# A change to a kernel

A Trainium2 kernel in Tile for eight cores. Each change is traced through the code before it is run; then its result is given, and at the end why.

## The inputs

From the reference program:

~~~python
D_MODEL = 1024
BATCH = 1
SEQ = 256
DEPTH = 2
GRID_W = 64
CTX_LEN = 256
NORM_EPS = 1e-6
N_MOD = 6
RET_HEADS = 4
RET_DK = 128
RET_DV = 256
RET_QK = RET_HEADS * RET_DK
RET_V = RET_HEADS * RET_DV
RET_CHUNK = 128
ROPE_BASE = 10000.0
CONV_W = 512
CONV_K = 3
POOL_WINDOWS = (2, 4, 8, 16)
POOL_GROUPS = 4
POOL_GDIM = 128
POOL_W = POOL_GROUPS * POOL_GDIM
N_BRANCH = 3
IN_SPLITS = (RET_QK, RET_QK, RET_V, RET_V, CONV_W, CONV_W, CONV_W, POOL_W, N_BRANCH * D_MODEL)
IN_WIDTH = 2 * RET_QK + 2 * RET_V + 3 * CONV_W + POOL_W + N_BRANCH * D_MODEL
N_GROUPS = 4
EXP_PER_GROUP = 4
N_EXPERTS = N_GROUPS * EXP_PER_GROUP
TOP_K_INNER = 2
D_FF_EXPERT = 512
kernel_name = 'hybrid_retention_conv_pool_hmoe_dit'
_drawn_inputs = setup_float32
def setup_float32(seed: int = 0) -> dict:
    key = jax.random.key(0)
    ks = jax.random.split(key, 26)
    f32 = jnp.float32
    def nrm(k, shape, scale):
        return jax.random.normal(k, shape, f32) * scale
    D = D_MODEL
    decay_base = jnp.log(2.0 ** jnp.arange(5, 5 + RET_HEADS, dtype=f32) - 1.0)
    return {
        'x': nrm(ks[0], (BATCH, SEQ, D), 1.0),
        'c': nrm(ks[1], (BATCH, D), 1.0),
        'ctx': nrm(ks[2], (BATCH, CTX_LEN, D), 1.0),
        'c_ctx': nrm(ks[3], (D,), 1.0),
        'w_ada': nrm(ks[4], (DEPTH, D, N_MOD * D), 0.5 * D ** -0.5),
        'b_ada': nrm(ks[5], (DEPTH, N_MOD * D), 0.02),
        'norm1': 1.0 + nrm(ks[6], (DEPTH, D), 0.05),
        'norm2': 1.0 + nrm(ks[7], (DEPTH, D), 0.05),
        'w_in': nrm(ks[8], (DEPTH, D, IN_WIDTH), D ** -0.5),
        'ret_decay': decay_base[None, None, :] + nrm(ks[9], (DEPTH, 2, RET_HEADS), 0.1),
        'conv_w': nrm(ks[10], (DEPTH, CONV_K, CONV_W), CONV_K ** -0.5),
        'pool_w': nrm(ks[11], (DEPTH, POOL_GROUPS, POOL_GDIM, POOL_GDIM), POOL_GDIM ** -0.5),
        'pool_scale': 1.0 + nrm(ks[12], (DEPTH, POOL_W), 0.1),
        'w_ret_out': nrm(ks[13], (DEPTH, RET_V, D), RET_V ** -0.5),
        'w_conv_out': nrm(ks[14], (DEPTH, CONV_W, D), CONV_W ** -0.5),
        'w_pool_out': nrm(ks[15], (DEPTH, POOL_W, D), POOL_W ** -0.5),
        'w_o': nrm(ks[16], (DEPTH, D, D), D ** -0.5),
        'w_rg': nrm(ks[17], (DEPTH, D, N_GROUPS), D ** -0.5),
        'b_rg': nrm(ks[18], (DEPTH, N_GROUPS), 0.01),
        'w_re': nrm(ks[19], (DEPTH, D, N_EXPERTS), D ** -0.5),
        'b_re': nrm(ks[20], (DEPTH, N_EXPERTS), 0.01),
        'w1': nrm(ks[21], (DEPTH, N_EXPERTS, D, D_FF_EXPERT), D ** -0.5),
        'w3': nrm(ks[22], (DEPTH, N_EXPERTS, D, D_FF_EXPERT), D ** -0.5),
        'w2': nrm(ks[23], (DEPTH, N_EXPERTS, D_FF_EXPERT, D), D_FF_EXPERT ** -0.5),
        'final_norm': 1.0 + nrm(ks[24], (D,), 0.05),
    }
def setup_float32(seed=0):
    import zlib
    import numpy as np
    out = dict(_drawn_inputs(seed))
    spreads = {}
    factors = {'b_rg': 7.793, 'b_re': 23.523}
    for name, (base, spread) in spreads.items():
        noise = np.random.default_rng([zlib.crc32(name.encode()), seed]).standard_normal(out[name].shape)
        drawn = base * np.exp(spread * noise) if base else spread * noise
        out[name] = jnp.asarray(drawn.astype(out[name].dtype))
    for name, factor in factors.items():
        out[name] = (out[name] * factor).astype(out[name].dtype)
    return out
def setup_inputs():
    return {k: jnp.asarray(v).astype(jnp.bfloat16) for k, v in setup_float32(0).items()}
~~~

## The kernel

This version passes the check below. Parts that the changes do not touch are left out, as marked.

~~~python
from contextlib import ExitStack
import ml_dtypes
import numpy as np
from concourse import mybir
import concourse.bass as bass
from concourse.kernels.custom_comms.mesh import tile_mesh_allgather_device, tile_mesh_alltoall_device
BF = mybir.dt.bfloat16
F32 = mybir.dt.float32
I32 = mybir.dt.int32
AF = mybir.ActivationFunctionType
ALU = mybir.AluOpType
AX = mybir.AxisListType
# ... lines 13 to 26 left out
def _tables():
# ... lines 28 to 31 left out
    col = np.tile(np.arange(64, dtype=np.float32), 4)
# ... lines 33 to 58 left out
def kernel(tc, ins, outs):
    nc = tc.nc
    V, S, P, T, SP = nc.vector, nc.scalar, nc.gpsimd, nc.tensor, nc.sync
    tab = {k: nc.inline_tensor(v, name="tab_" + k) for k, v in _tables().items()}
# ... lines 63 to 65 left out
    ctx = ExitStack()
    with ctx:
        cst = ctx.enter_context(tc.sbuf_pool(name="cst", bufs=1))
        wp = ctx.enter_context(tc.sbuf_pool(name="wp", bufs=1))
        hp = ctx.enter_context(tc.sbuf_pool(name="hp", bufs=1))
        sm = ctx.enter_context(tc.sbuf_pool(name="sm", bufs=2))
        ps = ctx.enter_context(tc.psum_pool(name="ps", bufs=6))
        pst = ctx.enter_context(tc.psum_pool(name="pst", bufs=2))
        stctx = ExitStack()
        act = stctx.enter_context(tc.sbuf_pool(name="setup", bufs=1))
        def PS(shape, dt=F32):
            return ps.tile(shape, dt, tag="ps", name="ps")
        def PT(shape, dt=BF):
            return pst.tile(shape, dt, tag="pt", name="pt")
        def gated(insts, on):
            for i in insts:
                tc.add_manual_dep(i.ins, on.ins.name, SYNC, reason="pace bulk loads")
        def paced(insts, depth=5):
            for a_, b_ in zip(insts, insts[depth:]):
                gated([b_], a_)
        rowsa = cst.tile([16, 128], BF, name="rowsa")
        rowsn = cst.tile([18, 128], BF, name="rowsn")
        rowsb = cst.tile([64, 128], BF, name="rowsb")
# ... lines 89 to 95 stand in the diff
            t, o = (rowsa, rowsn, rowsb)[late], r0[late]
            eng.dma_start(out=t[o:o + n, 0:w], in_=ap)
            loc[name] = (late, o)
            r0[late] += n
        rdec = cst.tile([128, 4], BF, name="rdec")
        S.dma_start(out=rdec[:], in_=ins["ret_decay"][:, :, :].flatten().unsqueeze(0).to_broadcast([128, 4]))
        rows("cc", S, ins["c_ctx"][:].rearrange("(k p) -> k p", p=128), 8, late=0)
        rows("c", S, ins["c"][0].rearrange("(k p) -> k p", p=128), 8, late=0)
        ident = cst.tile([128, 128], BF, name="ident")
        SP.dma_start(out=ident[:], in_=tab["identb"][:, :])
# ... lines 106 to 108 left out
        for t in range(4):
            src = ins["ctx"] if t < 2 else ins["x"]
            SP.dma_start(out=xin[:, t, :], in_=src[0, (t % 2) * 128:(t % 2) * 128 + 128, :])
            if t == 0:
                wA = SP.dma_start(out=wadaA[:], in_=ins["w_ada"][0, :, bass.ds(pid * 256, 256)].rearrange("(k p) n -> p k n", p=128))
                rows("b0a", SP, ins["b_ada"][0, bass.ds(pid * 256, 256)].rearrange("(k p) -> k p", p=128), 2, late=1)
        rows("psc", SP, ins["pool_scale"][:, :].rearrange("l (k p) -> (l k) p", p=128), 8)
        rows("fnorm", SP, ins["final_norm"][:].rearrange("(k p) -> k p", p=128), 8)
        rows("convw", SP, ins["conv_w"][:, :, :].rearrange("l k p -> (l k) p"), 6, 64)
        rows("norm2", SP, ins["norm2"][:, :].rearrange("l (k p) -> (l k) p", p=128), 16)
        rows("b0b", SP, ins["b_ada"][0, bass.ds(pid * 512 + 2048, 512)].rearrange("(k p) -> k p", p=128), 4)
        rows("b1", SP, ins["b_ada"][1, bass.ds(pid * 768, 768)].rearrange("(k p) -> k p", p=128), 6)
        T1 = act.tile([128, 640], I32, name="T1")
        T2 = act.tile([128, 640], I32, name="T2")
# ... lines 123 to 130 left out
        rope_t = cst.tile([128, 2, 256], F32, name="rope_t")
        cosb, sinb = rope_t[:, 0, :], rope_t[:, 1, :]
        pmb = cst.tile([128, 2, 256], BF, name="pmb")
        prb = cst.tile([128, 8], F32, name="prb")
        identf = cst.tile([128, 128], F32, name="identf")
        ui = cst.tile([128, 2, 128], BF, name="ui")
# ... lines 137 to 142 stand in the diff
            W = ins["w_in"][l]
            out = []
            def ld(col, off, n):
                out.append(SP.dma_start(out=win[:, :, col:col + n],
                                        in_=W[:, bass.ds(off, n)].rearrange("(k p) n -> p k n", p=128)))
# ... lines 148 to 150 left out
            if l == 0:
                out.append(SP.dma_start(out=rope_t[:], in_=tab["rope"][:, :, :]))
# ... lines 153 to 160 left out
            for b in range(3):
                ld(WC["gate"] + 128 * b, pid * 128 + 5120 + 1024 * b, 128)
            return win, out
        def load_out(l):
            L = {}
            out = []
            def t(nm, shape, src, sl=None):
                w = wp.tile(shape, BF, name=nm, tag=nm, bufs=1)
                out.append(SP.dma_start(out=w[:] if sl is None else w[sl], in_=src))
                L[nm] = w
            t("wcp", [128, 8, 128], ins["w_conv_out"][l].rearrange("(k p) n -> p k n", p=64), slice(0, 64))
            t("wpo", [128, 4, 128], ins["w_pool_out"][l].rearrange("(k p) n -> p k n", p=128))
            t("pw", [128, 4, 128], ins["pool_w"][l].rearrange("g c d -> c g d"))
            t("wr", [128, 8, 128], ins["w_ret_out"][l].rearrange("(k p) n -> p k n", p=128))
            t("wo", [128, 1024], ins["w_o"][l])
# ... lines 176 to 186 stand in the diff
                t = wp.tile([128, 4, 1024], BF, name="w2", tag="w2", bufs=2)
            else:
                t = wp.tile([128, 8, 512], BF, name=which, tag=which, bufs=2)
            i = SP.dma_start(out=t[:], in_=ins[which][l, e].rearrange("(k p) n -> p k n", p=128))
            return t, i
        win0, win0_i = load_win(0)
        bulk = win0_i[:]
        for t_, nm in ((prb, "pr"), (pmb, "pm"), (identf, "ident"), (ui, "ui")):
            src = tab[nm][bass.ds(pid, 1)] if nm in ("pr", "pm") else tab[nm]
            if nm in ("pr", "pm"):
                src = src.rearrange("o p k -> (o p) k" if nm == "pr" else "o p k t -> (o p) k t")
            else:
                src = src[:, :, :] if nm in ("rope", "ui") else src[:, :]
            i = SP.dma_start(out=t_[:], in_=src)
            bulk.append(i)
        wadaB = wp.tile([128, 8, 512], BF, name="wadaB", tag="w2", bufs=2)
        bulk.append(SP.dma_start(out=wadaB[:], in_=ins["w_ada"][0, :, bass.ds(pid * 512 + 2048, 512)].rearrange("(k p) n -> p k n", p=128)))
        L0, li = load_out(0)
        bulk += li
        xown = cst.tile([64, 1024], BF, name="xown")
        bulk.append(SP.dma_start(out=xown[0:32, :], in_=ins["ctx"][0, bass.ds(pid * 32, 32), :]))
        bulk.append(SP.dma_start(out=xown[32:64, :], in_=ins["x"][0, bass.ds(pid * 32, 32), :]))
        R0, li = load_router(0)
        bulk += li
# ... lines 211 to 224 stand in the diff
        T.transpose(colp[:], rowsa[:], ident[0:16, 0:16])
        msk = []
        for T_ in (T1, T2):
            m_ = act.tile([128, 640], BF, name="msk", bufs=2)
            msk_i = V.tensor_scalar(m_[:], T_[:], 0.0, KS, ALU.is_ge, ALU.mult)
            msk.append(m_)
        ccol = cst.tile([128, 16], F32, name="ccol")
        V.tensor_copy(ccol[:], colp[:])
        ccol = ccol[:]
        sc = cst.tile([128, 2, 8], BF, name="sc")
        thc = cst.tile([128, 16], F32, name="thc")
        th_i = S.activation(thc[:], ccol, AF.Tanh, scale=0.5)
        with tc.issue_after(msk_i.ins):
            V.scalar_tensor_tensor(sc[:].rearrange("p s k -> p (s k)"), thc[:], 1.0, ccol, ALU.add, ALU.mult)
        ssq = sm.tile([128, 5], F32, name="ssq0", bufs=1)
        sq_i = {}
        def square(E, t, c0, c1, slot, after):
            junk = act.tile([128, 1024], BF, name="junk", bufs=2)
            z = xin[:, t, c0:c1]
            with tc.issue_after(after.ins):
                if E is S:
                    sq_i[t] = S.activation(junk[:, c0:c1], z, AF.Square, accum_out=ssq[:, slot:slot + 1])
                else:
                    sq_i[t] = V.scalar_tensor_tensor(junk[:, c0:c1], z, 1.0, z, ALU.mult, ALU.mult, accum_out=ssq[:, slot:slot + 1])
# ... lines 249 to 260 left out
        D = []
# ... lines 262 to 292 left out
        def col(nm, o, n):
            late, b = loc[nm]
            return (cols if late == 2 else colsn)[:, b + o:b + o + n]
        def mod_part(w, nb, bias, nm, after=None, split=False):
# ... lines 297 to 313 left out
        def warm_up(count, after, src):
            wu = PS([128, 512], F32)
            with tc.issue_after(after.ins):
                for _ in range(count):
                    T.matmul(wu[:, 0:src.shape[-1]], ident[:], src, start=True, stop=True)
        mod_mm = [None]
        def scale_of(scv, nm, l, tag, after=None):
# ... lines 321 to 346 left out
        for k in range(8):
# ... lines 348 to 350 left out
            for s in range(2):
                dst = hT0[:, k, s * 256:(s + 1) * 256]
                src = tp[:, 2 * s:2 * s + 2].rearrange("p a b -> p (a b)")
# ... lines 354 to 367 left out
        xT = cst.tile([128, 8, 2, 32], F32, name="xT")
        def init_residual(pe, dve):
            for hf in range(2):
                xp = PT([128, 4, 64])
# ... lines 372 to 381 left out
        def mixer(l, hT, win, L, g1fn, prep, after_Y, after_send, at_start=None, mod0b=None):
            streams = [0, 1] if l == 0 else [1]
            ns = len(streams)
# ... lines 385 to 400 left out
            def rope(dst, src):
                t1 = act.tile([128, 256], F32, name="rp1", bufs=2)
                t2 = act.tile([128, 256], F32, name="rp2", bufs=2)
# ... lines 404 to 428 left out
            for kt in range(4):
                sp = PS([128, 512])
# ... lines 431 to 445 left out
            for t in ot:
# ... lines 447 to 449 left out
                ks = [0, 1] if t < 2 else [0, 1, 2, 3]
# ... lines 451 to 475 left out
            xp = PS([128, 512])
# ... lines 477 to 486 left out
            def fold(after_pe, after_dve, after_act):
# ... lines 488 to 497 left out
                dst = L["wcp"][64:128].rearrange("p (g h) n -> p h g n", h=2)
# ... lines 499 to 523 left out
            def norm(early_mm):
# ... lines 525 to 539 left out
                rs = sm.tile([128, nt], F32, name=f"hrs{l}", bufs=1)
# ... lines 541 to 582 left out
            for r in range(8):
                T.matmul(cp[:, 0:NQ], L["wcp"][0:64, r, :], YCA[0:64, r, :], start=(r == 0), stop=(r == 7))
                T.matmul(pp2[:, 0:NQ], L["wcp"][64:128, r, :], YCA[64:128, r, :], start=(r == 0), stop=(r == 7))
            m1 = act.tile([128, 512], F32, name="mg1", tag="f2a")
            m2_ = act.tile([128, 512], F32, name="mg2", tag="f2b")
            mT = g4[:, 3]
            V.scalar_tensor_tensor(m1[:, 0:NQ], gt[1][:, 0:NQ], 1.0, cp[:, 0:NQ], ALU.add, ALU.mult)
            V.scalar_tensor_tensor(m2_[:, 0:NQ], gt[2][:, 0:NQ], 1.0, pp2[:, 0:NQ], ALU.add, ALU.mult)
            V.tensor_tensor(m1[:, 0:NQ], m1[:, 0:NQ], m2_[:, 0:NQ], ALU.add)
            rp = PS([128, 512])
            for r in range(8):
                i = T.matmul(rp[:, 0:NQ], L["wr"][:, r, :], YRA[:, r, :], start=(r == 0), stop=(r == 7))
            prep_b = prep(last_mm[0], i, pwt_i[0], fold_i[0])
            for i in range(ns):
                z = slice(256 * i, 256 * i + 256)
                V.scalar_tensor_tensor(m2_[:, z], gt[0][:, z], 1.0, rp[:, z], ALU.add, ALU.mult)
                V.tensor_tensor(mT[:, z], m1[:, z], m2_[:, z], ALU.add)
            wo_mm = [None]
            def part(k):
                wop = PS([128, 512])
                for i in range(ns):
                    z = slice(256 * i, 256 * i + 256)
                    wo_mm[0] = T.matmul(wop[:, z], L["wo"][:, k * 128:(k + 1) * 128], mT[:, z], start=True, stop=True)
                return wop, wop[:, 0:NQ].rearrange("p (s r t) -> p r s t", s=ns, r=8), 0.5
            reduce_to_owners(part, l, ns, gate1, f"wo{l}", after_send,
                             lambda d: d.rearrange("p r (s t) -> p r s t", s=ns), sent=lambda: prep_b(wo_mm[0]))
# ... lines 609 to 614 stand in the diff
                    k = h * 4 + kk
# ... lines 616 to 624 stand in the diff
            if more is not None:
                sends = [fill(0), fill(1)]
                more(sends)
            recs = []
            for h in range(2):
                if more is None:
                    sends.append(fill(h))
                rec = act.tile([128, 8, 4 * n], BF, name=f"rec{nm}{h}", tag=f"rec{h}")
                tile_mesh_alltoall_device(tc, rec[:], sends[h][:].rearrange("p r k t -> p r (k t)"), replica_groups=G8,
# ... lines 634 to 639 stand in the diff
                first = None
                for r in range(8):
                    i = T.matmul(rp[:, 0:4 * n], ident[:], rec[:, r, :], start=(r == 0), stop=(r == 7))
# ... lines 643 to 706 stand in the diff
                with tc.issue_after(pe.ins):
                    z = natural(bb, n)
                S.copy(B2[:, 0:8 * n], z[:])
                warm_up(8, nat_mm[0], D[0][:, 0, :])
            return (wrf, bR, B2), finish
        def moe(l, a2, gate, prep, after_h, after_send):
            ns = 2 if l == 0 else 1
            n = ns * 32
            s0 = 2 - ns
            NT = 2 * ns
# ... lines 717 to 773 stand in the diff
            N2 = 2 * NT
            C = 128 if l == 0 else 96
# ... lines 776 to 796 stand in the diff
                      for e in range(2):
                          i = 2 * t + e
                          if val is None:
                              V.tensor_scalar(Pm[:, t, e, :], iota[:, 0:C], pos[:, i:i + 1], None, ALU.is_equal)
                          else:
                              V.tensor_scalar(Pm[:, t, e, :], iota[:, 0:C], pos[:, i:i + 1], val[:, i:i + 1], ALU.is_equal, ALU.mult)
                return Pm
            hs_i = [None, None]
            def gather(Pm, hstag):
                hs = act.tile([128, 8, 2 * C], BF, name="hs", tag=hstag)
                gps = [PS([128, 2, 2 * C]) for _ in range(4)]
                for t, k in ((t, 2 * i + j) for i in range(4) for t in range(NT) for j in range(2)):
                        T.matmul(gps[k // 2][:, k % 2, :], HN[:, k * 128 // F, t, k * 128 % F:k * 128 % F + 128], Pm[:, t].rearrange("p e s -> p (e s)"),
                                 start=(t == 0 and k % 2 == 0), stop=(t == NT - 1 and k % 2 == 1))
                for i in range(4):
# ... lines 812 to 818 stand in the diff
                    with tc.issue_after(pe.ins) if pe is not None else ExitStack():
                        for t in range(NT):
                            T.transpose(tp[0:C, t, :], Pw[:, t, e, :], ident[:])
                    S.copy(PTm[0:C, e, 0:NT * 128], tp[0:C, 0:NT].rearrange("p a b -> p (a b)"))
                return PTm
            def down(e, aT, ys):
                for h in range(2):
                    yp = PS([128, 512])
                    for m in range(4):
                        T.matmul(yp[0:C, :], aT[:, m, 0:C], MW[l, e, "w2"][:, m, h * 512:(h + 1) * 512], start=(m == 0), stop=(m == 3))
                    (S.copy if h else V.tensor_copy)(ys[0:C, e, h * 512:(h + 1) * 512], yp[0:C, :])
            def scattered(ys, PTm):
                def part(k):
# ... lines 832 to 841 stand in the diff
                    p1_ = PS([128, 4, C])
                    p3_ = PS([128, 4, C])
                    for z, p_ in (("w1", p1_), ("w3", p3_)):
                        for m in range(4):
                            for k in range(8):
                                i = T.matmul(p_[:, m, :], MW[l, e, z][:, k, m * 128:(m + 1) * 128], hs[:, k, e * C:(e + 1) * C],
# ... lines 848 to 850 left out
                    S.activation(s1[:, :, 0:C], p1_[:], AF.Silu)
                    aT = act.tile([128, 4, 128], BF, name="aT", bufs=2)
                    V.tensor_tensor(aT[:, :, 0:C], p3_[:], s1[:, :, 0:C], ALU.mult)
                    aTs.append(aT)
                PTm = scatter_matrix(mm[0])
                ys = act.tile([128, 2, 1024], BF, name="ys", tag="g4")
                for e in range(2):
                    down(e, aTs[e], ys)
# ... lines 859 to 865 stand in the diff
                    p = []
                    for z in ("w1", "w3"):
                        pz = PS([128, 512])
                        for k in range(8):
                            T.matmul(pz[0:C, :], hs[:, k, e * C:(e + 1) * C], MW[l, e, z][:, k, :], start=(k == 0), stop=(k == 7))
                        p.append(pz)
                    s1 = act.tile([128, 512], BF, name="s1", bufs=2)
                    S.activation(s1[0:C, :], p[0][0:C, :], AF.Silu)
                    V.tensor_tensor(s1[0:C, :], p[1][0:C, :], s1[0:C, :], ALU.mult)
                    at = PT([128, 4, 128])
                    for m in range(4):
                        T.transpose(at[:, m, 0:C], s1[0:C, m * 128:(m + 1) * 128], ident[0:C, 0:C])
                    aT = act.tile([128, 4, 128], BF, name="aT", bufs=2)
                    S.copy(aT[:, :, 0:C], at[:, :, 0:C])
                    down(e, aT, ys)
# ... lines 881 to 887 stand in the diff
                with tc.If(cv > C):
                    with tc.For_i(0, (cv + C - 1) // C - 1):
                        next_slots(sends)
            reduce_to_owners(experts(), l, ns, gate, f"moe{l}", after_send, dview, more)
        stctx.close()
        act = ctx.enter_context(tc.sbuf_pool(name="act", bufs=1, reuse_waits="tile"))
        state = {}
        def mod0b(after):
            fin = mod_part([(wadaB, b) for b in range(4)], 4, col("b0b", 0, 4), "0b", after, split=True)
            def finish(mine_after):
                state["m0b"] = fin(mine_after)
            return finish
        def g1_0():
            return state["m0b"][:, 0:8, :]
        def prep_0(pe0, pe, dve, prev):
            m0b = state["m0b"]
            init_residual(pe0, dve)
            state["a2"] = scale_of(m0b[:, 16:24, :], "norm2", 0, "a2_0", dve)
            state["prep"], fin = moe_prep(0, 2, state["a2"], m0b[:, 8:16, :], R0, pe, dve, prev)
            return fin
        def after_Y0(on):
            MW[0, 0, "w1"], i = moe_w(0, 0, "w1")
            MW[0, 0, "w3"], j = moe_w(0, 0, "w3")
            gated([i, j], on)
        def after_wo0(on):
            MW[0, 1, "w1"], i = moe_w(0, 1, "w1")
            gated([i], on)
        mixer(0, hT0, win0, L0, g1_0, prep_0, after_Y0, after_wo0, mod0b=mod0b)
        def after_h0(on):
            MW[0, 1, "w3"], i0 = moe_w(0, 1, "w3")
            MW[0, 0, "w2"], i1 = moe_w(0, 0, "w2")
            MW[0, 1, "w2"], i = moe_w(0, 1, "w2")
            wa = act.tile([128, 8, 512], BF, name="wada1a", tag="YCA")
            wb = act.tile([128, 8, 256], BF, name="wada1b", tag="Pt")
            j = SP.dma_start(out=wa[:], in_=ins["w_ada"][1, :, bass.ds(pid * 768, 512)].rearrange("(k p) n -> p k n", p=128))
            j2 = SP.dma_start(out=wb[:], in_=ins["w_ada"][1, :, bass.ds(pid * 768 + 512, 256)].rearrange("(k p) n -> p k n", p=128))
            state["wada1"] = [(wa, b) for b in range(4)] + [(wb, b) for b in range(2)]
            win1, ii = load_win(1)
            state["win1"] = win1
            state["win1_i"] = ii
            gated([i0, i1, i, j, j2] + ii[:4], on)
        def after_moe0(on):
            gated(state["win1_i"][4:9], on)
# ... lines 931 to 945 stand in the diff
        tile_mesh_allgather_device(tc, hg[:].rearrange("p r k s t -> p r (k s t)"), xh[:].rearrange("p k s t -> p (k s t)"),
                                   "R p f -> S p R f", replica_groups=G8, stream="hx1")
        hT1 = hp.tile([128, 8, 512], BF, name="hT1", tag="hT", bufs=2)
        for k in range(8):
# ... lines 950 to 959 stand in the diff
            o = list(o)
            for e, z in lst:
                MW[1, e, z], i = moe_w(1, e, z)
                o.append(i)
            gated(o, on)
# ... lines 965 to 978 stand in the diff
        for q in range(4):
            (SP if q % 2 else S).dma_start(out=outs[0][0][:, q * 256:(q + 1) * 256].rearrange("(r t) f -> t r f", t=32),
                                           in_=fa[q * 32:(q + 1) * 32])
~~~

## The check

Each version is built for the chip and then run in the instruction-level simulator with its race detector on. The run must end, and the outputs must be finite and agree with the reference within bounds. A version can fail by a data race, a semaphore race, a deadlock, NaN or inf, wrong values, a read of memory that it has not written, or a refusal by the build. The simulator fills memory that was never written with NaN and refuses most reads of bytes that still belong to an earlier tile. Tile gives a tile its slot at its first write; tiles of one tag take their slots in the order in which the code first writes them, while other ready work may be reordered; a deadlock over slots is found when the kernel is built.

## Change 1, to the kernel above

~~~diff
--- before.py
+++ after.py
@@ -89,7 +89,8 @@
         V.memset(rowsb[:], 0.0)
         warm = cst.tile([128, 1], F32, name="warm")
         V.memset(warm[:], 0.0)
-        first_act = S.activation(warm[:], warm[:], AF.Exp)
+        warm2 = cst.tile([128, 1], F32, name="warm2")
+        S.activation(warm2[:], warm[:], AF.Exp)
         loc = {}
         r0 = [0, 0, 0]
         def rows(name, eng, ap, n, w=128, late=2):
@@ -137,6 +138,10 @@
         upper, iota = ui[:, 0, :], ui[:, 1, :]
         ones = cst.tile([128, 128], BF, name="ones")
         V.memset(ones[:], 1.0)
+        eps1 = cst.tile([1, 128], F32, name="eps1")
+        V.memset(eps1[:], 1024e-6)
+        one1 = cst.tile([1, 128], F32, name="one1")
+        V.memset(one1[:], 1.0)
         WC = dict(q=0, k=128, c=256, b=320, x=384, v=576, g=704, p=832, gate=896)
         def load_win(l):
             win = wp.tile([128, 8, 1280], BF, name="win", tag="win", bufs=1)
@@ -176,11 +181,11 @@
             return L, out
         def load_router(l):
             wrt = wp.tile([128, 8, 20], BF, name=f"wrt{l}")
-            brt = wp.tile([64, 20], BF, name=f"brt{l}")
+            brt = wp.tile([64, 24], BF, name=f"brt{l}")
             o = [SP.dma_start(out=wrt[:, :, 0:4], in_=ins["w_rg"][l].rearrange("(k p) n -> p k n", p=128)),
                  SP.dma_start(out=wrt[:, :, 4:20], in_=ins["w_re"][l].rearrange("(k p) n -> p k n", p=128)),
                  SP.dma_start(out=brt[:, 0:4], in_=ins["b_rg"][l].unsqueeze(0).to_broadcast([64, 4])),
-                 SP.dma_start(out=brt[:, 4:20], in_=ins["b_re"][l].unsqueeze(0).to_broadcast([64, 16]))]
+                 SP.dma_start(out=brt[:, 8:24], in_=ins["b_re"][l].unsqueeze(0).to_broadcast([64, 16]))]
             return (wrt, brt), o
         def moe_w(l, e, which):
             if which == "w2":
@@ -211,14 +216,12 @@
         R1, li = load_router(1)
         bulk += li
         MW = {}
-        def rsqrt(out, x, shape, iters=2):
+        def rsqrt(out, x, shape, iters=2, exp2=0):
             y = sm.tile(shape, F32, name="rsy")
-            ti = sm.tile(shape, I32, name="rsi")
             t = sm.tile(shape, F32, name="rst")
-            V.tensor_scalar(ti[:], x.bitcast(I32), 1, None, ALU.logical_shift_right)
-            V.tensor_scalar(y[:].bitcast(I32), ti[:], -1.0, float(0x5F3759DF), ALU.mult, ALU.add)
+            V.tensor_scalar(y[:].bitcast(I32), x.bitcast(I32), -0.5, float(0x5F3759DF + (exp2 << 23)), ALU.mult, ALU.add)
             for it in range(iters):
-                V.scalar_tensor_tensor(t[:], y[:], -0.5, y[:], ALU.mult, ALU.mult)
+                V.scalar_tensor_tensor(t[:], y[:], -0.5 / 4 ** exp2, y[:], ALU.mult, ALU.mult)
                 V.tensor_tensor(t[:], t[:], x, ALU.mult)
                 V.scalar_tensor_tensor(out if it == iters - 1 else y[:], t[:], 1.5, y[:], ALU.add, ALU.mult)
         colp = PT([128, 16])
@@ -609,6 +612,7 @@
         def reduce_to_owners(part, l, ns, gate, nm, after, dview, more=None, sent=None):
             n = ns * 32
             s0 = 2 - ns
+            gated_mul = lambda k, mul: mul if ns == 2 else gate[:, k, 1:2]
             def fill(h):
                 send = act.tile([128, 8, 4, n], BF, name=f"send{nm}{h}", tag=f"send{h}")
                 for kk in range(4):
@@ -616,9 +620,9 @@
                     _, srcv, mul = part(k)
                     dst = dview(send[:, :, kk, :])
                     if kk % 2:
-                        fill_mm[0] = S.activation(dst, srcv, AF.Copy, scale=mul)
+                        fill_mm[0] = S.activation(dst, srcv, AF.Copy, scale=gated_mul(k, mul))
                     else:
-                        V.tensor_scalar(dst, srcv, mul, None, ALU.mult)
+                        V.tensor_scalar(dst, srcv, gated_mul(k, mul), None, ALU.mult)
                 return send
             fill_mm = [None]
             sends = []
@@ -634,6 +638,8 @@
                                           stream=f"{nm}{h}")
                 recs.append(rec)
             if sent is not None:
+                with tc.issue_after(fill_mm[0].ins):
+                    S.activation(warm2[:], warm[:], AF.Exp)
                 sent()
             for h, rec in enumerate(recs):
                 rp = PS([128, 256])
@@ -643,64 +649,83 @@
                     first = first or i
                 if h == 0:
                     after(first)
+                xs = xT[:, 4 * h:4 * h + 4, s0:2, :]
+                if ns == 1:
+                    res_add[h] = V.tensor_tensor(xs, xs, rp[:, 0:4 * n].rearrange("p (k s t) -> p k s t", k=4, s=ns), ALU.add)
+                    continue
                 yg = act.tile([128, 256], F32, name="yg", bufs=2)
                 y4 = yg[:, 0:4 * n].rearrange("p (k s t) -> p k s t", k=4, s=ns)
                 V.tensor_tensor(y4, rp[:, 0:4 * n].rearrange("p (k s t) -> p k s t", k=4, s=ns),
                                 gate[:, 4 * h:4 * h + 4, s0:2].unsqueeze(3).to_broadcast([128, 4, ns, 32]), ALU.mult)
-                xs = xT[:, 4 * h:4 * h + 4, s0:2, :]
-                V.tensor_tensor(xs, xs, y4, ALU.add)
+                res_add[h] = V.tensor_tensor(xs, xs, y4, ALU.add)
+        res_add = [None, None]
         def sumsq(ns, rep):
             n = ns * 32
             s0 = 2 - ns
             sq = act.tile([128, 8, 128], BF, name="sq")
-            for k in (0, 4):
-                src = xT[:, k:k + 4, s0:2, :].rearrange("p k s t -> p k (s t)")
-                S.activation(sq[:, k:k + 4, 0:rep * n].rearrange("p k (q t) -> p k q t", q=rep),
-                             src.unsqueeze(2).to_broadcast([128, 4, rep, n]), AF.Square)
-            return sq
-        def token_rstd(sq, n):
-            sp = PS([128, 1])
-            for k in range(8):
-                sumsq_mm[0] = T.matmul(sp[:], sq[:, k, :], ones[:, 0:1], start=(k == 0), stop=(k == 7))
-            ms = sm.tile([128, 1], F32, name="ms")
+            for k, m, E in ((0, 4, S), (4, 2, S), (6, 2, V)):
+                src = xT[:, k:k + m, s0:2, :].rearrange("p k s t -> p k (s t)").unsqueeze(2).to_broadcast([128, m, rep, n])
+                dst = sq[:, k:k + m, 0:rep * n].rearrange("p k (q t) -> p k q t", q=rep)
+                if E is S:
+                    S.activation(dst, src, AF.Square)
+                else:
+                    with tc.issue_after(res_add[1].ins):
+                        sq_dve = V.tensor_tensor(dst, src, src, ALU.mult)
+            return sq, sq_dve
+        def token_rstd(sp):
             xh_ = sm.tile([128, 1], F32, name="xh_")
-            ti = sm.tile([128, 1], I32, name="ti")
             y = sm.tile([128, 1], F32, name="y_")
             t = sm.tile([128, 1], F32, name="t_")
-            V.tensor_scalar(ms[:], sp[:], 1.0 / 1024, 1e-6, ALU.mult, ALU.add)
-            V.tensor_scalar(xh_[:], sp[:], -0.5 / 1024, -0.5e-6, ALU.mult, ALU.add)
-            V.tensor_scalar(ti[:], ms[:].bitcast(I32), 1, None, ALU.logical_shift_right)
-            V.tensor_scalar(y[:].bitcast(I32), ti[:], -1.0, float(0x5F3759DF), ALU.mult, ALU.add)
+            V.tensor_scalar(y[:].bitcast(I32), sp[:].bitcast(I32), -0.5, float(0x5F3759DF + (5 << 23)), ALU.mult, ALU.add)
+            V.tensor_scalar(xh_[:], sp[:], -0.5 / 1024, None, ALU.mult)
             for it in range(2):
                 V.scalar_tensor_tensor(t[:], y[:], xh_[:], y[:], ALU.mult, ALU.mult)
                 V.scalar_tensor_tensor(y[:], t[:], 1.5, y[:], ALU.add, ALU.mult)
             return y
-        sumsq_mm = [None]
         nat_mm = [None]
-        def natural(src, n):
+        def natural(src, n, xp=None, ks=range(8)):
             Q = 128 // n
             K = 8 // Q
-            xp = PS([128, 8 * n])
-            for k in range(8):
+            xp = PS([128, 8 * n]) if xp is None else xp
+            for k in ks:
                 q = k // K
                 nat_mm[0] = T.transpose(xp[q * n:(q + 1) * n, (k % K) * 128:(k % K + 1) * 128], src[:, k, 0:n], identf[:])
             return xp
+        def rstd_natural(sq, src, n, between=None):
+            sp = PS([128, 1])
+            xp = PS([128, 8 * n])
+            i = T.matmul(sp[:], eps1[:], one1[:, 0:1], start=True, stop=False)
+            for h in range(2):
+                with tc.issue_after(i.ins):
+                    for k in range(4 * h, 4 * h + 4):
+                        i = T.matmul(sp[:], sq[:, k, :], ones[:, 0:1], start=False, stop=(k == 7))
+                if h == 1 and between is not None:
+                    with tc.issue_after(i.ins):
+                        i = between()
+                with tc.issue_after(i.ins):
+                    natural(src, n, xp, range(4 * h, 4 * h + 4))
+                i = nat_mm[0]
+            return token_rstd(sp), xp
         def moe_prep(l, ns, a2, b2, R, pe, dve, after):
             n = ns * 32
             s0 = 2 - ns
             wrt, brt = R
-            wrf = cst.tile([128, 8, 20], F32, name="wrf", tag="wrf")
+            wrf = cst.tile([128, 8, 24], F32, name="wrf", tag="wrf")
             with tc.issue_after(after.ins):
-                S.copy(wrf[:], wrt[:])
+                S.copy(wrf[:, :, 0:4], wrt[:, :, 0:4])
+                S.activation(wrf[:, :, 4:8], wrt[:, :, 0:4], AF.Copy, scale=2.0 ** 100)
+                S.copy(wrf[:, :, 8:24], wrt[:, :, 4:20])
             bb = act.tile([128, 8, 64], F32, name="bb", tag="xa")
             with tc.issue_after(dve.ins):
               V.tensor_copy(bb[:, :, 0:n].rearrange("p k (s t) -> p k s t", s=ns),
                           b2[:, :, s0:2].unsqueeze(3).to_broadcast([128, 8, ns, 32]))
-            lb = PS([64, 20])
+            lb = PS([64, 24])
             for k in range(8):
               with tc.issue_after(pe.ins):
                 T.matmul(lb[0:n, :], bb[:, k, 0:n], wrf[:, k, :], start=(k == 0), stop=(k == 7))
-            bR = cst.tile([64, 20], F32, name="bR", tag="bR")
+            bR = cst.tile([64, 24], F32, name="bR", tag="bR")
+            with tc.issue_after(dve.ins):
+                V.tensor_scalar(brt[:, 4:8], brt[:, 0:4], 2.0 ** 100, None, ALU.mult)
             V.tensor_tensor(bR[0:n], lb[0:n, :], brt[0:n], ALU.add)
             B2 = act.tile([128, 1024], F32, name="B2", tag="B2")
             def finish(pe):
@@ -717,57 +742,59 @@
             wrf, bR, B2 = prep
             Q = 128 // n
             F = 8 * n
-            sq = sumsq(ns, Q)
+            sq, sq_dve = sumsq(ns, Q)
             xa = act.tile([128, 8, 64], F32, name="xa", tag="xa")
             for h in range(2):
-                V.tensor_tensor(xa[:, 4 * h:4 * h + 4, 0:n].rearrange("p k (s t) -> p k s t", s=ns), xT[:, 4 * h:4 * h + 4, s0:2, :],
-                                a2[:, 4 * h:4 * h + 4, s0:2].unsqueeze(3).to_broadcast([128, 4, ns, 32]), ALU.mult)
-            rs = token_rstd(sq, n)
-            with tc.issue_after(sumsq_mm[0].ins):
-                xnp = natural(xa, n)
+                with tc.issue_after(sq_dve.ins) if h else ExitStack():
+                    V.tensor_tensor(xa[:, 4 * h:4 * h + 4, 0:n].rearrange("p k (s t) -> p k s t", s=ns), xT[:, 4 * h:4 * h + 4, s0:2, :],
+                                    a2[:, 4 * h:4 * h + 4, s0:2].unsqueeze(3).to_broadcast([128, 4, ns, 32]), ALU.mult)
+            lp = PS([64, 24])
+            def logits():
+                for k in range(8):
+                    i = T.matmul(lp[0:n, :], xa[:, k, 0:n], wrf[:, k, :], start=(k == 0), stop=(k == 7))
+                return i
+            rs, xnp = rstd_natural(sq, xa, n, logits)
+            warm_up(10 if l == 0 else 14, nat_mm[0], D[0][:, 0, :])
             hN = act.tile([128, 512], BF, name="hN")
-            V.scalar_tensor_tensor(hN[:, 0:F], xnp[:], rs[:], B2[:, 0:F], ALU.mult, ALU.add)
+            lg = sm.tile([64, 24], F32, name="lg", bufs=1)
+            seq = [V.scalar_tensor_tensor(lg[0:n], lp[0:n, :], rs[0:n], bR[0:n], ALU.mult, ALU.add)]
+            def then(fn, *a):
+                with tc.issue_after(seq[0].ins):
+                    seq[0] = fn(*a)
+            def hN_piece(i):
+                z = slice(i * F // 4, (i + 1) * F // 4)
+                then(V.scalar_tensor_tensor, hN[:, z], xnp[:, z], rs[:], B2[:, z], ALU.mult, ALU.add)
+            sc1 = lambda nm, w: sm.tile([64, w], F32, name=nm, bufs=1)
+            hN_piece(0)
+            ng = sc1("ng", 2)
+            with tc.issue_after(seq[0].ins):
+                seq[0] = V.tensor_reduce(ng[0:n], lg[0:n, 0:8].rearrange("p (a g) -> p a g", a=2), AX.X, ALU.max, negate=True)
+            hN_piece(1)
+            ex = sc1("ex", 4)
+            gs = sc1("gs", 1)
+            S.activation(ex[0:n], lg[0:n, 0:4], AF.Exp, bias=ng[0:n, 0:1], accum_out=gs[0:n])
+            lm = sc1("lm", 16)
+            then(V.scalar_tensor_tensor, lm[0:n].rearrange("p (g e) -> p g e", g=4), lg[0:n, 4:8].unsqueeze(2).to_broadcast([n, 4, 4]),
+                 ng[0:n, 1:2], lg[0:n, 8:24].rearrange("p (g e) -> p g e", g=4), ALU.add, ALU.add)
+            hN_piece(2)
+            top = sc1("top", 8)
+            then(V.max, top[0:n], lm[0:n])
+            hN_piece(3)
             HN = act.tile([128, Q, NT, F], BF, name=f"HN{l}", tag="YRA")
             tile_mesh_allgather_device(tc, HN[:].rearrange("p q g f -> p (q g) f"), hN[:, 0:F], "R (x a) f -> S (R a) x f",
                                        sizes=dict(a=16), replica_groups=G8, stream=f"HN{l}")
-            lp = PS([64, 20])
-            with tc.issue_after(sumsq_mm[0].ins):
-                for k in range(8):
-                    lp_mm = T.matmul(lp[0:n, :], xa[:, k, 0:n], wrf[:, k, :], start=(k == 0), stop=(k == 7))
-            warm_up(18 if l == 0 else 26, lp_mm, D[0][:, 0, :])
-            lg = sm.tile([64, 20], F32, name="lg", bufs=1)
-            V.scalar_tensor_tensor(lg[0:n], lp[0:n, :], rs[0:n], bR[0:n], ALU.mult, ALU.add)
-            sc1 = lambda nm, w: sm.tile([64, w], F32, name=nm, bufs=1)
-            gmax = sc1("gmax", 1)
-            V.tensor_reduce(gmax[0:n], lg[0:n, 0:4], AX.X, ALU.max)
-            pen = sc1("pen", 4)
-            V.tensor_scalar(pen[0:n], lg[0:n, 0:4], gmax[0:n], -1e30, ALU.is_lt, ALU.mult)
-            lm = sc1("lm", 16)
-            V.tensor_tensor(lm[0:n].rearrange("p (g e) -> p g e", g=4), lg[0:n, 4:20].rearrange("p (g e) -> p g e", g=4),
-                            pen[0:n].unsqueeze(2).to_broadcast([n, 4, 4]), ALU.add)
-            gz = sc1("gz", 4)
-            V.tensor_scalar(gz[0:n], lg[0:n, 0:4], gmax[0:n], None, ALU.subtract)
-            th = sc1("th", 4)
-            S.activation(th[0:n], gz[0:n], AF.Tanh, scale=0.5)
-            top = sc1("top", 8)
-            V.max(top[0:n], lm[0:n])
             mid = sc1("mid", 1)
-            V.tensor_scalar(mid[0:n], top[0:n, 0:1], top[0:n, 1:2], -0.5, ALU.add, ALU.mult)
+            then(V.tensor_scalar, mid[0:n], top[0:n, 0:1], top[0:n, 1:2], -0.5, ALU.add, ALU.mult)
             t2 = sc1("t2", 16)
-            S.activation(t2[0:n], lm[0:n], AF.Tanh, bias=mid[0:n])
-            dn = sc1("dn", 4)
-            V.tensor_scalar(dn[0:n], th[0:n], -1.0, 1.0, ALU.mult, ALU.add)
-            V.reciprocal(dn[0:n], dn[0:n])
-            ex = sc1("ex", 4)
-            gs = sc1("gs", 1)
-            V.scalar_tensor_tensor(ex[0:n], th[0:n], 1.0, dn[0:n], ALU.add, ALU.mult, accum_out=gs[0:n])
+            t2_i = S.activation(t2[0:n], lm[0:n], AF.Tanh, bias=mid[0:n])
+            with tc.issue_after(t2_i.ins):
+                S.activation(warm2[:], warm[:], AF.Silu)
             gtop = sc1("gtop", 1)
-            V.reciprocal(gtop[0:n], gs[0:n])
-            V.tensor_scalar(gtop[0:n], gtop[0:n], 0.5, None, ALU.mult)
+            then(V.reciprocal, gtop[0:n], gs[0:n])
             sel = sc1("sel", 16)
-            V.tensor_scalar(sel[0:n], lm[0:n], top[0:n, 1:2], gtop[0:n], ALU.is_ge, ALU.mult)
+            then(V.tensor_scalar, sel[0:n], lm[0:n], top[0:n, 1:2], gtop[0:n], ALU.is_ge, ALU.mult)
             cb = sc1("cb", 16)
-            V.scalar_tensor_tensor(cb[0:n], t2[0:n], 1.0, sel[0:n], ALU.add, ALU.mult)
+            then(V.scalar_tensor_tensor, cb[0:n], t2[0:n], 1.0, sel[0:n], ALU.add, ALU.mult)
             CB = sm.tile([128, NT, 2], F32, name=f"CB{l}", bufs=1)
             tile_mesh_alltoall_device(tc, CB[:], cb[0:n], "R (g a) (S e) -> S (R a) g e", sizes=dict(a=16, e=2),
                                       replica_groups=G8, stream=f"CB{l}")
@@ -776,21 +803,21 @@
             cbv = CB[:].rearrange("p t e -> p (t e)")
             mk = sm.tile([128, N2], BF, name=f"mk{l}", bufs=1)
             after_h(V.tensor_scalar(mk[:], cbv, 0.0, None, ALU.is_gt))
-            off = sm.tile([128, N2], F32, name=f"off{l}", bufs=1)
+            off = sm.tile([128, N2], BF, name=f"off{l}", bufs=1)
             V.tensor_scalar(off[:], cbv, 0.0, 4096.0, ALU.is_le, ALU.mult)
             pp = PS([128, N2])
-            T.matmul(pp[:], upper, mk[:], start=True, stop=(NT == 1))
+            T.matmul(pp[:], upper, mk[:], start=True, stop=False)
             for t in range(NT - 1):
                 T.matmul(pp[:, 2 * t + 2:N2].rearrange("p (t e) -> p t e", e=2), ones[:],
-                         mk[:, 2 * t:2 * t + 2].unsqueeze(1).to_broadcast([128, NT - 1 - t, 2]), start=False, stop=(t == NT - 2))
+                         mk[:, 2 * t:2 * t + 2].unsqueeze(1).to_broadcast([128, NT - 1 - t, 2]), start=False, stop=False)
+            T.matmul(pp[:], ident[:], off[:], start=False, stop=True)
             pos = sm.tile([128, N2], F32, name=f"pos{l}", bufs=1)
-            V.tensor_tensor(pos[:], pp[:], off[:], ALU.add)
             ctp = PS([128, 2])
             for t in range(NT):
                 T.matmul(ctp[:], ones[:], mk[:, 2 * t:2 * t + 2], start=(t == 0), stop=(t == NT - 1))
             cnt = sm.tile([1, 1], I32, name=f"cnt{l}", bufs=1)
             V.tensor_reduce(cnt[:], ctp[0:1, :], AX.X, ALU.max)
-            def one_hot(nm, val, tag, dve=None):
+            def one_hot(nm, pos, val, tag, dve=None):
                 Pm = act.tile([128, NT, 2, C], BF, name=nm, tag=tag)
                 with tc.issue_after(dve.ins) if dve is not None else ExitStack():
                   for t in range(NT):
@@ -812,7 +839,7 @@
                     hs_i[i % 2] = (V.tensor_copy if i % 2 else S.copy)(hs[:, 2 * i:2 * i + 2, :], gps[i][:])
                 return hs
             def scatter_matrix(pe=None):
-                Pw = one_hot(f"Pw{l}", cbv, "f2b", hs_i[1])
+                Pw = one_hot(f"Pw{l}", pos, cbv, "f2b", hs_i[1])
                 PTm = act.tile([128, 2, 512], BF, name="PTm")
                 for e in range(2):
                     tp = PT([128, 4, 128])
@@ -832,10 +859,12 @@
                     yp = PS([128, 512])
                     for e in range(2):
                         T.matmul(yp[:, 0:NT * 128], ys[0:C, e, k * 128:(k + 1) * 128], PTm[0:C, e, 0:NT * 128], start=(e == 0), stop=(e == 1))
-                    return yp, yp[:, 0:NT * 128].rearrange("p (g r a) -> p r g a", g=NT, r=8), 1.0
+                    return yp, yp[:, 0:NT * 128].rearrange("p (g r a) -> p r g a", g=NT, r=8), 0.5
                 return part
             def experts():
-                hs = gather(one_hot(f"Pm{l}", None, "o"), "send0")
+                Pm = one_hot(f"Pm{l}", pp, None, "o")
+                V.tensor_copy(pos[:], pp[:])
+                hs = gather(Pm, "send0")
                 aTs = []
                 mm = []
                 for e in range(2):
@@ -859,7 +888,7 @@
                 return scattered(ys, PTm)
             def next_slots(sends):
                 V.tensor_scalar(pos[:], pos[:], -float(C), None, ALU.add)
-                hs = gather(one_hot(f"Pm{l}x", None, "o"), "B2")
+                hs = gather(one_hot(f"Pm{l}x", pos, None, "o"), "B2")
                 PTm = scatter_matrix()
                 ys = act.tile([128, 2, 1024], BF, name="ys", tag="g4")
                 for e in range(2):
@@ -881,7 +910,7 @@
                 part = scattered(ys, PTm)
                 for k in range(8):
                     dst = dview(sends[k // 4][:, :, k % 4, :])
-                    V.tensor_tensor(dst, part(k)[1], dst, ALU.add)
+                    V.scalar_tensor_tensor(dst, part(k)[1], 0.5 if l == 0 else gate[:, k, 1:2], dst, ALU.mult, ALU.add)
             dview = lambda d: d.rearrange("p r (g a) -> p r g a", a=16)
             def more(sends):
                 cv = nc.values_load(cnt[0:1, 0:1], min_val=0, max_val=128 * NT)
@@ -931,15 +960,14 @@
         moe(0, state["a2"], state["m0b"][:, 24:32, :], state["prep"], after_h0, after_moe0)
         m1 = mod_part(state["wada1"], 6, col("b1", 0, 6), "1")
         a1 = scale_of(m1[:, 8:16, :], "norm1", 1, "a1_1")
-        sq = sumsq(2, 1)
+        sq, _ = sumsq(2, 1)
         sp = PS([128, 64])
+        i = T.matmul(sp[:], one1[:], eps1[:, 0:64], start=True, stop=False)
         for k in range(8):
-            sumsq_mm[0] = T.matmul(sp[:], ones[:], sq[:, k, 0:64], start=(k == 0), stop=(k == 7))
-        warm_up(34, sumsq_mm[0], D[0][:, 0, :])
-        ms = sm.tile([128, 64], F32, name="msb")
-        V.tensor_scalar(ms[:], sp[:], 1.0 / 1024, 1e-6, ALU.mult, ALU.add)
+            i = T.matmul(sp[:], ones[:], sq[:, k, 0:64], start=False, stop=(k == 7))
+        warm_up(34, i, D[0][:, 0, :])
         rsb = sm.tile([128, 64], F32, name="rsb")
-        rsqrt(rsb[:], ms[:], [128, 64])
+        rsqrt(rsb[:], sp[:], [128, 64], exp2=5)
         xh = act.tile([128, 8, 2, 32], BF, name="xh", bufs=1)
         V.tensor_tensor(xh[:], xT[:], rsb[:].rearrange("p (s t) -> p s t", s=2).unsqueeze(1).to_broadcast([128, 8, 2, 32]), ALU.mult)
         hg = act.tile([128, 8, 8, 2, 32], BF, name="hg", tag="YRA")
@@ -950,10 +978,14 @@
             for s in range(2):
                 modulate_T(hT1[:, k, s * 256:(s + 1) * 256].rearrange("p (r t) -> p r t", r=8), hg[:, :, k, s, :], k, s, a1, m1[:, 0:8, :])
         L1, L1_i = load_out(1)
+        half1 = cst.tile([128, 2, 8, 2], F32, name="half1")
         def g1_1():
-            return m1[:, 16:24, :]
+            return half1[:, 0]
         def prep_1(pe0, pe, dve, prev):
             state["a2_1"] = scale_of(m1[:, 32:40, :], "norm2", 1, "a2_1", dve)
+            for i, c in enumerate((16, 40)):
+                with tc.issue_after(dve.ins):
+                    V.tensor_scalar(half1[:, i], m1[:, c:c + 8, :], 0.5, None, ALU.mult)
             state["prep1"], fin = moe_prep(1, 1, state["a2_1"], m1[:, 24:32, :], R1, pe, dve, prev)
             return fin
         def moe1_w(lst, on, o=()):
@@ -965,14 +997,15 @@
         nop = lambda on: None
         mixer(1, hT1, state["win1"], L1, g1_1, prep_1, lambda on: moe1_w([(0, "w3"), (1, "w1")], on), lambda on: moe1_w([(1, "w3")], on),
               lambda on: moe1_w([(0, "w1")], on, L1_i + state["win1_i"][9:]))
-        moe(1, state["a2_1"], m1[:, 40:48, :], state["prep1"], lambda on: moe1_w([(0, "w2"), (1, "w2")], on), nop)
-        sq = sumsq(1, 4)
+        moe(1, state["a2_1"], half1[:, 1], state["prep1"], lambda on: moe1_w([(0, "w2"), (1, "w2")], on), nop)
+        sq, sq_dve = sumsq(1, 4)
         xf = act.tile([128, 8, 64], F32, name="xf", tag="xa")
-        V.tensor_tensor(xf[:, :, 0:32], xT[:, :, 1, :], col("fnorm", 0, 8).unsqueeze(2).to_broadcast([128, 8, 32]), ALU.mult)
-        rs = token_rstd(sq, 32)
+        for h in range(2):
+            with tc.issue_after(sq_dve.ins) if h else ExitStack():
+                V.tensor_tensor(xf[:, 4 * h:4 * h + 4, 0:32], xT[:, 4 * h:4 * h + 4, 1, :],
+                                col("fnorm", 4 * h, 4).unsqueeze(2).to_broadcast([128, 4, 32]), ALU.mult)
         fs = act.tile([128, 256], BF, name="fs")
-        with tc.issue_after(sumsq_mm[0].ins):
-            xfn = natural(xf, 32)
+        rs, xfn = rstd_natural(sq, xf, 32)
         V.tensor_scalar(fs[:], xfn[:], rs[:], None, ALU.mult)
         fa = act.tile([128, 8, 256], BF, name="fa", tag="YRA")
         tile_mesh_allgather_device(tc, fa[:], fs[:], "R p f -> S p R f", replica_groups=G8, stream="out")
~~~

### Trace

1. Hunks in order.
 - `first_act` and the in-place Exp go; `warm2` becomes the output.
 - `eps1`, `one1`: [1,128] F32 in `cst`, filled by `memset`.
 - `brt` widens to 24 columns, with `b_re` at 8:24.
 - `rsqrt` drops the shift and gains `exp2`.
 - `reduce_to_owners`: `gated_mul`, a `warm2` Exp, a short residual add for ns=1, `res_add`.
 - `sumsq` is split over S and V. `token_rstd` takes `sp`. `natural` takes `xp, ks`. `rstd_natural` is new.
 - `moe_prep`: `wrf`, `lb`, `bR` have 24 columns.
 - `moe`: new routing chain. `off` is bf16 and enters `pp` by a matmul. `one_hot` takes `pos`.
 - The factor 0.5 moves; `next_slots` is scaled; `half1` is new; the final norm is reordered.

2. Do any names vanish while still used? `first_act` and `sumsq_mm` have no reader in the printed new lines. Hidden ranges (249-260, 297-313 and others) could hold one; nothing printed shows it. `res_add` is assigned in the kernel scope after the `def` but before any call. `sumsq` reads `res_add[1].ins` first in `moe(0)`, after `mixer(0)` has run both trips of the `enumerate(recs)` loop.

3. The seed of rsqrt. `x` is now sum + 1024e-6, and the wanted value is 32/sqrt(x). Adding 5<<23 to the bit pattern multiplies the guess by 32; 0x5F3759DF + 41943040 = 1639406047, under 2^31. In the Newton step t = y·(-0.5/1024)·y·x, whose fixed point is y² = 1024/x. Right. With `exp2=0`, `4 ** 0` = 1 keeps other callers. The fp32 rounding of an integer near 2^30 is about 64 units of a mantissa of 2^23, corrected by two iterations. `token_rstd` does the same with `xh_` = -0.5/1024·sp. Reading `sp[:].bitcast(I32)` from PSUM is a 4-byte aligned read, and `V.tensor_tensor(t[:], t[:], x, ...)` has only one PSUM input.

4. Does epsilon reach every element? `T.matmul(sp[:], eps1[:], one1[:, 0:1], start=True, stop=False)`: K=1, M=128, N=1 gives 1024e-6 on 128 partitions. The `sq` matmuls then use `start=False`, k=0..7, last with `stop`. The Trainium skill on PSUM says a matmul without `first_mm` accumulates where the bit is set, and the first matmul set the whole column. For layer 1, `one1[:]` against `eps1[:, 0:64]` fills [128,64]. Both `memset` calls stand before any use. Between, transposes go to `xp`, another PSUM tile padded to its own bank, so their clearing does not touch `sp`.

5. Slots of tag `ps` (6). First writes come as `sp`, `xp`, `lp`, then the warm-up tile: four. If the epsilon matmul issues early it holds one slot until `token_rstd`, while earlier tiles drain through readers that do not depend on it. The order chain is eps → sq 0..3 → natural 0..3 → sq 4..7 → logits → natural 4..7, all on PE. It needs `xa` half 0 from V with no edge from this chain, and half 1 after `sq_dve`, which follows `res_add[1]`. V never waits for a later PE item here, so there is no cycle.

6. `sumsq` coverage: chunks 0-3 S, 4-5 S, 6-7 V; all eight k. For n=32, rep=4: 128 columns; for n=64, rep=2: 128; layer 1, rep=1: 64, and only 0:64 is read. `sq_dve` is set on the last trip. `natural` with n=64: K=4, so ks 0..3 write partitions 0-63, 4..7 write 64-127. With n=32: K=2, q=0,1 then 2,3. All of `xp` is written.

7. Columns of the router. `wrf` 0:4, 4:8 (scaled 2^100), 8:24 are written by three S instructions. `brt` 0:4 and 8:24 come by DMA, 4:8 by V before `bR` is formed. Scaling by a power of two is exact and 2^100 times logits of order ten stays far below 2^127, so `lg[4:8]` is a scaled copy of `lg[0:4]`. The reduce over [n,2,4] with `negate=True` gives -max of each half in `ng`. For the best group `lg + ng1` is exactly 0, so `lm` equals the expert logits; for others even one ulp of difference, for logits near one, is near 1e23, so `lm` is hugely negative yet finite. Tanh of it saturates to -1 and `sel` is 0.

8. Weights: formerly exp(gz) by (1+th)/(1-th); now Exp with bias `ng[...,0:1]` and `accum_out=gs`. `gtop` = 1/gs lacks the 0.5. Is it restored? `scattered` returns 0.5, used when ns=2; for ns=1 `gated_mul` gives `half1`, 0.5 times the gate. The mixer had 0.5 already, and `half1[:, 0]` carries it. `next_slots` uses 0.5 or `gate[:, k, 1:2]`, matching what is in `sends`. Each factor appears once, and the ns=1 branch no longer multiplies by the gate on receipt.

9. Is `half1` written before it is read? `prep_1` writes both halves from m1 16:24 and 40:48; `prep(...)` is called in `mixer` before `reduce_to_owners`. `g1_1` only returns a view, so an early call reads nothing. Whether the hidden mixer lines read `gate1` sooner is not shown; its printed use is the reduce.

10. Operand legality. The scale of the Copy ACTIVATE is now a [128,1] F32 pointer; the Trainium skill on ScalarE names per-partition pointers for scale. `V.tensor_scalar` takes the same pointer. In `next_slots`, `part(k)[1]` is the one PSUM input. `lm`'s two SBUF inputs start at partition 0, one quadrant.

11. Positions. `off` is 0 or 4096, exact in bf16; `ident` times `off` adds it to `pp` in fp32, values below 4608. The first matmul covers all N2 columns with `start=True`; the last has `stop=True`. `one_hot(f"Pm{l}", pp, None, "o")` uses `pp` as a pointer scalar in PSUM; pointer scalars do not count against the one-PSUM-tensor rule on VectorE. `V.tensor_copy(pos[:], pp[:])` then fills `pos` before `scatter_matrix` and `next_slots`. `pp`, `ctp` and the four `gps` are six slots; both of the former drain through V alone.

12. The `then` chain: `hN_piece` for F=512 takes 128 columns four times, for F=256 takes 64; all written before the allgather. The chain is V-only; `gtop` waits for S's Exp, which waits for `ng`, earlier in the chain. S's Tanh waits for `mid`; `cb` waits for Tanh. No loop back. `warm2` is written by S only and read by none.

13. Final norm: `xf` is filled in two halves, `col("fnorm", 4 * h, 4)` indexes correctly, and `rstd_natural` runs without `between`. `cst` grows by little over 1 KiB while `ms`, `ti`, `rsi` and other `sm` tiles go; the total cannot be formed.

14. Weighing: no fault met. The riskiest new access is the direct read of `pp` in PSUM as a scalar before `pos` exists; `V.tensor_copy(pos[:], pp[:])` inside `experts()` then fills `pos` for its later readers. What remains is hidden use of removed names and builder checks on the new operand forms. The forecast is that the version passes.

Verdict before the run: it passes the check (chance of passing: 80 in 100).

### Result

The version was refused by the build.

~~~text
AssertionError: scalar_tensor_tensor: in0 lowers to [[512, 128], [16, 8], [128, 4], [1, 16]], which has 3 free dimensions of more than one element; the compiler back end takes at most two besides the partition dimension (contiguous dimensions merge: slice or rearrange the operand so that they do, or issue one scalar_tensor_tensor per outer index) (the compiler back end: "ScalarTensorTensor instruction requires 2D or 3D inputs")
~~~

## Trying a fix

The message names `in0` of a `scalar_tensor_tensor`: partition step 512, then [16, 8], [128, 4], [1, 16]. Those are the strides of `yp`, [128, 512], viewed in `scattered` as `p r g a` with r=8, g=NT=4 and a=16. Steps 16, 128 and 1 do not merge in that order, so three free dimensions remain, one above the limit. In `next_slots` the change replaced `V.tensor_tensor` by `V.scalar_tensor_tensor` to scale that view, and this set the refusal off. Layer 1 has NT=2 and the same three dimensions. A repair must keep the scale and give each `scalar_tensor_tensor` at most two. Slicing one g leaves [16, 8], [1, 16], which merge, while `dst` keeps r and a. Slicing r would need eight instructions. The view's other reader, `fill`, uses other instructions and passed.

~~~diff
--- before.py
+++ after.py
@@ -911,5 +911,7 @@
                 for k in range(8):
                     dst = dview(sends[k // 4][:, :, k % 4, :])
-                    V.scalar_tensor_tensor(dst, part(k)[1], 0.5 if l == 0 else gate[:, k, 1:2], dst, ALU.mult, ALU.add)
+                    yv = part(k)[1]
+                    for g in range(NT):
+                        V.scalar_tensor_tensor(dst[:, :, g, :], yv[:, :, g, :], 0.5 if l == 0 else gate[:, k, 1:2], dst[:, :, g, :], ALU.mult, ALU.add)
             dview = lambda d: d.rearrange("p r (g a) -> p r g a", a=16)
             def more(sends):
~~~

Each sliced operand has at most two free dimensions: 128 contiguous elements in `yp`, eight runs of 16 in `dst`. The NT slices cover every g once, and `part(k)` is still called once per k, so the PSUM tile count is unchanged. The new `lm` operand has only two free dimensions. The risk is a second fault behind the first: the build had not reached layer 1's pointer scales, `half1` or the final norm, and no values were compared. Chance of passing: 80 in 100.

The patched version was refused by the build.

~~~text
(Matmult: I-837)Source Kernel "test_kernel:timed_kernel"File "kernel.py",line 692 [INTERNAL_ERROR] [NCC_IBIR151] PSUM partition on transpose matrix multiplication outputs must be 0, got partition 64 instead! - Please open a support ticket at https:/issues/new. You may also be able to obtain more information using the 'XLA_IR_DEBUG' and 'XLA_HLO_DEBUG' environment variables.
~~~

### A second try, on top of the first

The run shows the first fault gone: the message no longer names `scalar_tensor_tensor`, and a second one that it hid shows. Counted through the hunks, line 692 is the `T.transpose` in `natural`. With n=64, Q=2 and K=4, so k=4..7 have q=1 and the output starts at partition 64, which the back end refuses for a transpose. With n=32 partitions 32, 64 and 96 follow. The same call stood in the passing kernel. The change set it off likely through its context, since `rstd_natural` splits the transposes and puts them between `sq` matmuls and logits; the message does not settle this. The layout needs both halves, so this repair writes partition 64 by another form. A plain matmul of `src[:, k, 0:n]` against `identf` gives the same values, keeps the new order and mends every caller.

~~~diff
--- before.py
+++ after.py
@@ -690,5 +690,5 @@
             for k in ks:
                 q = k // K
-                nat_mm[0] = T.transpose(xp[q * n:(q + 1) * n, (k % K) * 128:(k % K + 1) * 128], src[:, k, 0:n], identf[:])
+                nat_mm[0] = T.matmul(xp[q * n:(q + 1) * n, (k % K) * 128:(k % K + 1) * 128], src[:, k, 0:n], identf[:], start=True, stop=True)
             return xp
         def rstd_natural(sq, src, n, between=None):
~~~

A plain matmul is outside the named rule on transpose outputs, and output partitions 32, 64 and 96 are legal column tiles. Each product is a value times 1.0 plus zeros, in fp32, so the numbers stay within bounds. `start=True` clears bits only in the bank of `xp`, where nothing accumulates. The risk is that the unexplained change of context also upsets another instruction, or that values, never yet compared, are wrong. Chance of passing: 66 in 100.

The patched version passed the check.

The run confirms that the build accepts both patches and that the values agree in the simulator; the patched version was not run on a chip. The patches cure the fault for the check. They cost NT adds per k instead of one, and fp32 identity matmuls replace the transposes everywhere in `natural`. "The change set it off likely through its context" is unproven: the partition refusal first showed with the first patch applied, which may itself have brought it, so "a second one that it hid" is unproven too.

## Why change 1 failed

The deciding rule, at most two free dimensions besides the partition once contiguous ones merge, comes from the message and binds `scalar_tensor_tensor`. Before the change these lines were protected by their instruction: the passing kernel built `V.tensor_tensor` on the same view. `dst` was no obstacle, since its g and a merge and leave it two.

The second rule, also from a message, is that a transpose's PSUM output starts at partition 0. It cannot be the whole condition: the passing kernel held the same `T.transpose` call for the same n and was built. What made the back end apply it here, the new order around `natural`, another part of the change or the sliced adds of the first patch, the runs shown do not settle. Plain matmuls are outside that rule, and the build took them at those partitions.

On a chip. The build refuses this version, so no program exists and nothing reaches a chip.

The trace in hindsight. Step 10 went wrong. It visited `V.scalar_tensor_tensor(dst, part(k)[1], ...)` and closed it with "`part(k)[1]` is the one PSUM input", assuming that one PSUM tensor input settles legality. It never lowered the view to steps and counts. Step 8 looked at the same line only for its factor of 0.5.

Both the old and new lines are printed: the change swaps `V.tensor_tensor` for `V.scalar_tensor_tensor` around an unchanged operand, so acceptance of the first instruction does not carry over to the second.

The other new use with a shaped in0, for `lm`, broadcasts to `[n, 4, 4]`: two free dimensions, so the count separates it from the refused one. The seed constant, the column coverage of `sumsq` and the placement of the halves in steps 3, 6 and 8 recount correctly, and the patched version keeps all three.

The refusal of the transpose was not readable from the change: the call in `natural` is unchanged in form, and the kernel that contains it had passed.

To carry over. For every `scalar_tensor_tensor` that a change adds or gives a new operand, also where it replaces another instruction on an unchanged view, lower each operand to steps and counts, merge contiguous dimensions, and check that at most two free dimensions remain.
